# A change to a kernel

A Trainium2 kernel in Tile. Each change is traced through the code before it is run; then its result is given, and at the end why.

## The inputs

From the reference program:

~~~python
D_MODEL = 1024
BATCH = 1
SEQ = 256
DEPTH = 2
GRID_W = 64
CTX_LEN = 256
HEAD_DIM = 64
A_HEADS = 8
A_KV_HEADS = 2
B_HEADS = 8
NB_KH_MAX = 8
NB_KW = 16
C_HEADS = 16
C_KV_HEADS = 2
C_WINDOW = 128
Q_BLOCK = 128
D_FF = 2816
CONV_W = 3
ROPE_THETA = 10000.0
LN_EPS = 1e-5
RMS_EPS = 1e-6
NEG = -1e30
DN_ALPHA = (2 * DEPTH) ** 0.25
DN_BETA = (8 * DEPTH) ** -0.25
N_EVEN = (DEPTH + 1) // 2
N_ODD = DEPTH // 2
A_Q = A_HEADS * HEAD_DIM
A_KV = A_KV_HEADS * HEAD_DIM
B_W = B_HEADS * HEAD_DIM
EVEN_IN = A_Q + 2 * A_KV + 3 * B_W
EVEN_MIX = A_Q + B_W
C_Q = C_HEADS * HEAD_DIM
C_KV = C_KV_HEADS * HEAD_DIM
ODD_IN = C_Q + 2 * C_KV
ODD_MIX = C_Q
EPS = 1e-6
CONV_CH = 512
CONV_WIDTH = 31
N_HEADS = 8
V_DIM = 2 * HEAD_DIM
QK_W = N_HEADS * 2 * HEAD_DIM
ATTN_W = N_HEADS * V_DIM
ROPE_BASE = 10000.0
POOL_CH = 512
POOL_WINDOWS = (2, 4, 8, 16)
POOL_GROUP = POOL_CH // len(POOL_WINDOWS)
N_BRANCH = 3
D_FF_2 = -(-(8 * D_MODEL) // (3 * 256)) * 256
N_MOD = 6
COL_A = 0
def setup_inputs(seed=0):
    out = dict(first_inputs(seed))
    for name, value in second_inputs(seed + 1).items():
        if name != "x":
            out[name + "_2"] = value
    return out
def setup_inputs(seed=0):
    import zlib
    import numpy as np
    out = dict(_drawn_inputs(seed))
    spreads = {}
    factors = {'ctx': 4.601,
     'ada_b': 5.574,
     'ev_q_gain': 8.0,
     'ev_k_gain': 8.0,
     'ev_rpb': 8.0,
     'od_sink': 8.0,
     'ffn_conv_b': 8.0,
     'g_pre_mix_2': 6.291,
     'g_post_mix_2': 6.661,
     'b_gate_2': 8.0,
     'conv_b_2': 8.0,
     'conv_ln_g_2': 8.0,
     'conv_ln_b_2': 8.0,
     'lam_q1_2': 8.0,
     'lam_k1_2': 8.0,
     'lam_q2_2': 3.695,
     'lam_k2_2': 4.314,
     'subln_g_2': 8.0,
     'g_pre_ffn_2': 5.025,
     'g_post_ffn_2': 7.005}
    for name, (base, spread) in spreads.items():
        noise = np.random.default_rng([zlib.crc32(name.encode()), seed]).standard_normal(out[name].shape)
        drawn = base * np.exp(spread * noise) if base else spread * noise
        out[name] = __import__('jax').numpy.asarray(drawn.astype(out[name].dtype))
    for name, factor in factors.items():
        out[name] = (out[name] * factor).astype(out[name].dtype)
    return out
~~~

## The kernel

This version passes the check below. Parts that the changes do not touch are left out, as marked.

~~~python
import math
from contextlib import ExitStack
import concourse.bass as bass
import concourse.tile as tile
from concourse import mybir
from concourse.masks import make_identity
F32 = mybir.dt.float32
F32R = mybir.dt.float32r
BF16 = mybir.dt.bfloat16
AF = mybir.ActivationFunctionType
ALU = mybir.AluOpType
AX = mybir.AxisListType.X
PSUM = bass.MemoryType.PSUM
P = 128
D = 1024
NFF = 22
ALPHA = 4 ** 0.25
NEG = -1e30
def swap16(ap):
    return ap.rearrange("p n (a b c) -> p n a b c", a=2, b=2)
class Stream:
    LOADS, SPLITS = 4, 2
    def __init__(self, b, pool_l):
        self.b, self.pool_l = b, pool_l
        self.items, self.raw, self.hl = [], {}, {}
# ... lines 26 to 36 stand in the diff
class Builder:
    def __init__(self, tc, A, out, cut=None):
        self.tc, self.nc, self.A, self.out, self.cut = tc, tc.nc, A, out, cut
        self.uid = 0
    def mark(self, label):
        pass
    def nm(self, s):
        self.uid += 1
        return f"{s}_{self.uid}"
    def pool(self, st, name, space=None, side=None):
        kw = {} if space is None else {"space": space}
        if side is not None:
            kw["side"] = side
        return st.enter_context(self.tc.tile_pool(name=self.nm(name), bufs=1, **kw))
    def setup(self, st):
        nc, A = self.nc, self.A
        self.cp = self.pool(st, "const")
        self.wp = self.pool(st, "weights")
        self.xp = self.pool(st, "xp")
        self.ps = None
        self.dp = self.pool(st, "dram", bass.MemoryType.DRAM)
        cp = self.cp
        self.idn = cp.tile([P, P], F32, name="idn")
        make_identity(nc, self.idn)
        self.idr = cp.tile([P, P], F32R, name="idr")
        nc.vector.tensor_copy(self.idr, self.idn)
        self.idb = cp.tile([P, P], BF16, name="idb")
        nc.vector.tensor_copy(self.idb, self.idn)
        self.mhalf = cp.tile([P, 8], F32, name="mhalf")
        nc.vector.memset(self.mhalf, -0.5)
        self.modT = {}
        self.gate = {}
        self.cs = {}
        for blk in (1, 2):
            c = cp.tile([P, 8, 2], F32, name=f"c{blk}")
            nc.scalar.dma_start(c, A[f"c{blk}"])
            s = cp.tile([P, 8, 32], F32, name=f"cs{blk}")
            nc.gpsimd.memset(s, 0.0)
            nc.scalar.activation(s[:, :, 0:2], c, AF.Silu)
            self.cs[blk] = s
    def phase(self, st, mm, ax, o=0):
        st = st.enter_context(ExitStack())
        old = self.ps
        self.ps = (self.pool(st, "ps", PSUM), {"mm": mm, "ax": ax, "o": o})
        def back():
            self.ps = old
        st.callback(back)
    def psum(self, tag, dt=F32):
        pool, bufs = self.ps
        return pool.tile([P, 512], dt, tag=tag, name=self.nm(tag), bufs=bufs[tag])
    def wload(self, ap, n):
        w = self.wp.tile([P, 1024], F32, tag="wr", name=self.nm("wr"), bufs=4)
        self.nc.sync.dma_start(w[:, :n], ap)
        return w
    def wsplit(self, w, n, pool_l=False):
        nc, wp = self.nc, self.wp
        h = wp.tile([P, 1024], F32R, tag="wh", name=self.nm("wh"), bufs=3)
        l = wp.tile([P, 1024], F32R, tag="wl", name=self.nm("wl"), bufs=3)
        nc.scalar.copy(h[:, :n], w[:, :n])
        eng = nc.gpsimd if pool_l else nc.vector
        eng.tensor_tensor(l[:, :n], w[:, :n], h[:, :n], ALU.subtract)
        return h, l
    def wget(self, ap, n, pool_l=False):
        return self.wsplit(self.wload(ap, n), n, pool_l)
    def mm(self, o, s, m, start, stop):
        self.nc.tensor.matmul(o, s, m, start=start, stop=stop, skip_group_check=True)
    def mm3(self, o, sh, sl, mh, ml, start, stop):
        self.mm(o, sh, mh, start, False)
        self.mm(o, sh, ml, False, False)
        self.mm(o, sl, mh, False, stop)
    def ada(self, key, blk, w, b):
# ... lines 108 to 113 left out
        items = []
        for m in (1, 0, 2, 4, 3, 5):
# ... lines 116 to 127 left out
            def bias(_, m=m, st=st):
# ... lines 129 to 134 left out
            def turn(_, m=m, st=st):
# ... lines 136 to 143 left out
            for k in range(8):
                items.append((w[k * P:(k + 1) * P, m * D:(m + 1) * D], lambda wt, f=prod, k=k: f(wt, k=k)))
            items.append((None, bias))
            items.append((None, turn))
        return items
    def run_ada(self, items, n):
        for _ in range(n):
            if items:
                ap, f = items.pop(0)
                f(None if ap is None else self.wload(ap, D))
    def stream_ada(self, ws, items, n):
        res = []
        for _ in range(n):
            if items:
                ap, f = items.pop(0)
                if ap is None:
                    res.append(lambda f=f: f(None))
                else:
                    i = ws.add(ap, D, split=False)
                    res.append(lambda f=f, i=i: f(ws.get(i)))
        return res
    def bcast(self, pool, ap, tag, bufs=1):
# ... lines 166 to 171 left out
    def small(self, shape, tag, bufs=4):
# ... lines 173 to 198 left out
    def AB(self, gT, bT, sh, sc):
# ... lines 200 to 203 left out
        if bT is None:
# ... lines 205 to 210 left out
    def new_hT(self):
        self.hH = [self.xp.tile([P, 2, 512], F32R, tag="hH", name=self.nm("hH"), bufs=4) for _ in range(4)]
        self.hL = [self.xp.tile([P, 2, 512], F32R, tag="hL", name=self.nm("hL"), bufs=4) for _ in range(4)]
# ... lines 214 to 222 left out
        a, b = ab
        c0 = seg * 256
        for kp in range(4):
            pt = self.psum("ax")
            pv = pt.rearrange("p (k t) -> p k t", k=2)
            for kk in range(2):
                k = 2 * kp + kk
                for i in range(2):
                    nc.tensor.transpose(pv[:, kk, i * P:(i + 1) * P], z[i][:, k * P:(k + 1) * P], self.idn)
            hf = pool.tile([P, 2, 256], F32, tag="hf", name=self.nm("hf"), bufs=2)
            for kk in range(2):
                k = 2 * kp + kk
                nc.scalar.activation(hf[:, kk, :], pv[:, kk, :], AF.Identity, bias=b[:, seg, k:k + 1], scale=a[:, seg, k:k + 1])
            self.split(self.hH[kp][:, :, c0:c0 + 256], self.hL[kp][:, :, c0:c0 + 256], hf)
    def rhs(self, k, c0, c1):
        return self.hH[k // 2][:, k % 2, c0:c1], self.hL[k // 2][:, k % 2, c0:c1]
    def mmT(self, units, stat, tiles, ncol, lag=0, pool_l=False, pack=False):
        if pack:
            two = [self.psum("mm") for _ in range(len(tiles) // 2)]
            banks = {t: two[i // 2][:, (i % 2) * 256:(i % 2) * 256 + 256] for i, t in enumerate(tiles)}
        else:
            banks = {t: self.psum("mm") for t in tiles}
        nk = sum(len(u[1]) for u in units)
        first = {t: not pack or i % 2 == 0 for i, t in enumerate(tiles)}
        done = {t: 0 for t in tiles}
        def step(t, w, kcs):
            h, l = w
            for i, k in enumerate(kcs):
                sh, sl = stat(k, t)
                done[t] += 1
                o = banks[t][:, :ncol]
                wh, wl = h[:, i * ncol:(i + 1) * ncol], l[:, i * ncol:(i + 1) * ncol]
                self.mm(o, sh, wh, first[t], False)
                self.mm(o, sh, wl, False, False)
                self.mm(o, sl, wh, False, done[t] == nk)
                first[t] = False
        lat = [t for t in tiles if t < 2]
        cx = [t for t in tiles if t >= 2]
        held = []
        for ap, kcs in units:
            w = self.wget(ap, len(kcs) * ncol, pool_l)
            for t in lat:
                step(t, w, kcs)
            held.append((w, kcs))
            if len(held) > lag:
                w2, k2 = held.pop(0)
                for t in cx:
                    step(t, w2, k2)
        for w2, k2 in held:
            for t in cx:
                step(t, w2, k2)
        return banks
    def mmF(self, o, w, off, n, rhs):
        h, l = w
        for i in range(n):
            mh, ml = rhs(i)
            c = off + i * P
            self.mm3(o, h[:, c:c + P], l[:, c:c + P], mh, ml, i == 0, i == n - 1)
    def chunks(self, ws, units, stat, tiles, ncol, banks, pack=False):
        nk = sum(len(k) for _, k in units)
        ids = [(ws.add(ap, len(kcs) * ncol), kcs) for ap, kcs in units]
        done = {t: 0 for t in tiles}
        def chunk(ui, i, t):
            if ui == 0:
                if pack:
                    if i % 2 == 0:
                        banks["_"] = self.psum("mm")
                    banks[t] = banks["_"][:, (i % 2) * 256:(i % 2) * 256 + 256]
# ... lines 291 to 297 stand in the diff
                wh, wl = h[:, j * ncol:(j + 1) * ncol], l[:, j * ncol:(j + 1) * ncol]
                self.mm(o, sh, wh, done[t] == 0 and (not pack or i % 2 == 0), False)
# ... lines 300 to 306 stand in the diff
            while len(pend) <= d:
                pend.append([])
            pend[d].append(f)
        def entry(fs):
            def run():
                for f in fs:
# ... lines 313 to 325 stand in the diff
                while extra and (ne - len(extra)) * len(flat) < ne * (i + 1):
                    entry([extra.pop(0)])
            lead = gr["lead"]
            for i, f in enumerate(gr["trs"]):
# ... lines 330 to 336 stand in the diff
            ready[g] = min(ready[g], len(main))
        return main, ready
    def weave(self, main, slots, ready, tick=None):
        def step(i):
            main[i]()
            if tick is not None:
                tick(i)
        n = {}
        for g, _ in slots:
            n[g] = n.get(g, 0) + 1
        groups = sorted(n)
        seen = dict.fromkeys(groups, 0)
        i, last = 0, 0
        for g, f in slots:
            later = [ready[x] for x in groups if x > g]
            end = max(later[0] if later else len(main), ready[g])
            last = max(last, ready[g] + (seen[g] + 0.5) * (end - ready[g]) / n[g])
            seen[g] += 1
            while i < len(main) and i < last:
                step(i)
                i += 1
            f()
        while i < len(main):
            step(i)
            i += 1
    def unit_slots(self, units):
        n = len(units)
        plan = ((("S", 0), ("Fb", 3)), (("V", 2), ("Fc", 3)), (("N", 0), ("T", 1), ("F2", 3)))
        slots, g = [], 0
        for i in range(n + 3):
            if i < n:
                g = max(g, units[i][0])
            for slot in plan:
                fs = [units[i - d][1][s] for s, d in slot if 0 <= i - d < n and s in units[i - d][1]]
                if fs:
                    def run(fs=fs):
                        for f in fs:
                            f()
                    slots.append((g, run))
        return slots
    def rope(self, pool, o, src, cosT, sinT, n):
        nc = self.nc
        t2 = pool.tile([P, n, 64], F32, tag=f"rope2{n}", name=self.nm("rope2"), bufs=2)
        nc.vector.tensor_tensor(o, src, cosT, ALU.mult)
        sv, ov, tv = swap16(src), swap16(t2), swap16(sinT)
        for i in range(2):
            nc.vector.tensor_tensor(ov[:, :, :, i, :], sv[:, :, :, 1 - i, :], tv[:, :, :, i, :], ALU.mult)
        nc.gpsimd.tensor_tensor(o, o, t2, ALU.add)
    def stack_h(self, q_st, k_st, fq, fk, nk, scale=None):
        nc = self.nc
        if q_st is not None:
            if scale is None:
                nc.scalar.copy(q_st[:, :, 0, :], fq)
            else:
                nc.scalar.mul(q_st[:, :, 0, :], fq, scale)
        if k_st is not None:
            nc.scalar.copy(k_st[:, :, 0:2, :], fk.rearrange("p n (o d) -> p n o d", o=1).broadcast_to([P, nk, 2, 64]))
    def stack_l(self, q_st, k_st, fq, fk, nk, scale=None):
        nc = self.nc
        if q_st is not None:
            if scale is None:
                nc.vector.tensor_tensor(q_st[:, :, 1, :], fq, q_st[:, :, 0, :], ALU.subtract)
            else:
                nc.vector.scalar_tensor_tensor(q_st[:, :, 1, :], fq, scale, q_st[:, :, 0, :], ALU.mult, ALU.subtract)
        if k_st is not None:
            fb = fk.rearrange("p n (o d) -> p n o d", o=1).broadcast_to([P, nk, 2, 64])
            nc.vector.tensor_tensor(k_st[:, :, 2:4, :], fb, k_st[:, :, 0:2, :], ALU.subtract)
    def tr_stack(self, dst, srcs, eng):
# ... lines 405 to 407 left out
        for i, s in enumerate(srcs):
# ... lines 409 to 413 left out
    def tr_p(self, pool, srcs):
        nc = self.nc
        pt = self.psum("ax")
        for i, s in enumerate(srcs):
# ... lines 418 to 423 left out
    def exp_p(self, pool, banks, nm, sm):
        ps = []
        for i, b in enumerate(banks):
# ... lines 427 to 435 left out
    def unit1(self, pool, q, ks, ctx, vs, o, first, last, close, extra=None, sink=None):
        nc = self.nc
        st = {}
        def S():
# ... lines 440 to 443 left out
            else:
                bs = [self.psum("ax") for _ in range(2)]
            c = slice(256, 512) if ctx else slice(0, 512)
            for i in range(2):
                self.mm(bs[i], q(i), ks[0][:, c], True, False)
                if extra is not None:
                    extra(bs[i], i)
# ... lines 451 to 456 left out
            if sink is not None:
                nc.vector.tensor_scalar(nm, nm, sink[1], None, ALU.min)
            st["p"], st["sm"] = self.exp_p(pool, bs, nm, sm), sm
            if sink is not None:
                st["e"] = self.small([P, 2], "psk", 8)
                nc.scalar.activation(st["e"], nm, AF.Exp, bias=sink[0], scale=1.0)
        def N():
            sm = st["sm"]
            if sink is not None:
# ... lines 466 to 468 left out
            for i in range(2):
                p = st["p"][i]
                if sink is not None:
# ... lines 472 to 478 left out
        def V():
            if first:
# ... lines 481 to 483 left out
            for k in range(n):
                H, L = st["pt"][k // 2]
                c = slice((k % 2) * 256, (k % 2) * 256 + 256)
                vh, vl = vs(k)
                self.mm(ob, vh, H[:, c], first and k == 0, False)
                self.mm(ob, vh, L[:, c], False, False)
                self.mm(ob, vl, H[:, c], False, last and k == n - 1)
            if last:
                close(ob)
        return {"S": S, "N": N, "T": T, "V": V}
    def vecs(self, name, n, pool=None):
        t = (pool or self.cp).tile([P, n], F32, name=self.nm(name))
        self.nc.scalar.dma_start(t, self.A[name])
        return t
    def b1_start(self):
        nc, A = self.nc, self.A
        mod = self.modT["b1l0"]
        a = self.small([P, 2, 8], "A", 2)
        nc.vector.tensor_scalar(a, mod[1], 1.0, None, ALU.add)
        b = mod[0]
        self.new_hT()
        with ExitStack() as st:
            pool = self.pool(st, "start")
            xts = []
            for kp in range(4):
                xt = pool.tile([P, 2, 512], F32, name=self.nm("xT"))
                nc.sync.dma_start(xt, A["xT"][kp])
                xts.append(xt)
            for kp in range(4):
                hf = pool.tile([P, 2, 512], F32, tag="hfs", name=self.nm("hfs"), bufs=2)
                for kk in range(2):
                    k = 2 * kp + kk
                    for seg in range(2):
                        sl = slice(seg * 256, seg * 256 + 256)
                        nc.scalar.activation(hf[:, kk, sl], xts[kp][:, kk, sl], AF.Identity,
                                             bias=b[:, seg, k:k + 1], scale=a[:, seg, k:k + 1])
                self.split(self.hH[kp], self.hL[kp], hf)
    def hstat(self, k, t):
        return self.rhs(k, t * P, (t + 1) * P)
    def yT_tiles(self, pool, T):
        self.yT = [pool.tile([P, T], F32, name=self.nm("yT")) for _ in range(8)]
    def y_split(self, pool, T):
        self.yH = [pool.tile([P, T], F32R, name=self.nm("yH")) for _ in range(8)]
        self.yL = [pool.tile([P, T], F32R, name=self.nm("yL")) for _ in range(8)]
        for c in range(8):
            self.nc.scalar.copy(self.yH[c], self.yT[c])
            self.nc.vector.tensor_tensor(self.yL[c], self.yT[c], self.yH[c], ALU.subtract)
    def even_mixer(self, pool, ada):
        nc, A = self.nc, self.A
        T = 512
        rc = pool.tile([P, 2, 64], F32, name="rc")
        rs = pool.tile([P, 2, 64], F32, name="rs")
        nc.gpsimd.dma_start(rc, A["rope_c"])
        nc.gpsimd.dma_start(rs, A["rope_s"])
        gq = pool.tile([P, 2, 2, 64], F32, name="gq")
        nc.gpsimd.dma_start(gq, A["qk_gain"].rearrange("(o a) b d -> o a b d", o=1).broadcast_to([P, 2, 2, 64]))
        nc.vector.tensor_scalar(gq[:, 0], gq[:, 0], 0.125, None, ALU.mult)
        gain = pool.tile([P, 5, 64], F32, name="gain5")
        gcos = pool.tile([P, 2, 5, 64], F32, name="gcos5")
        gsin = pool.tile([P, 2, 5, 64], F32, name="gsin5")
        for h in range(5):
            w = 0 if h < 4 else 1
            nc.gpsimd.tensor_copy(gain[:, h, :], gq[:, w, 0, :])
            for t in range(2):
                nc.gpsimd.tensor_tensor(gcos[:, t, h, :], gq[:, w, 0, :], rc[:, t, :], ALU.mult)
                nc.gpsimd.tensor_tensor(gsin[:, t, h, :], gq[:, w, 1, :], rs[:, t, :], ALU.mult)
        tiles = [0, 1, 2, 3]
        ws = Stream(self, True)
        def group(g):
            isA = g < 2
# ... lines 554 to 576 stand in the diff
                    ss = self.small([P, 5], "ss")
                    nc.vector.reduce_sum(ss, sq, axis=AX)
                    sv = self.small([P, 5], "sv")
                    nc.vector.tensor_scalar(sv, ss, 1.0 / 64, 1e-6, ALU.mult, ALU.add)
                    G["sr", t] = self.small([P, 5], "sr")
                    self.rpow(G["sr", t], sv, 5)
                    nc.scalar.copy(G["v"][:, t, 0, 64:128], banks[t][:, 320:384])
                def e2():
                    src = banks[t][:, 0:320].rearrange("p (n d) -> p n d", d=64)
                    nc.vector.tensor_tensor(G["v"][:, t, 1, 64:128], banks[t][:, 320:384], G["v"][:, t, 0, 64:128], ALU.subtract)
                    tn = pool.tile([P, 5, 64], F32, tag="tn", name=self.nm("tn"), bufs=2)
                    nc.vector.tensor_tensor(tn, src, G["sr", t].rearrange("p (n o) -> p n o", o=1).broadcast_to([P, 5, 64]), ALU.mult)
                    f = pool.tile([P, 5, 64], F32, tag="f", name=self.nm("f"), bufs=2)
                    if t < 2:
                        self.rope(pool, f, tn, gcos[:, t], gsin[:, t], 5)
                    else:
                        nc.gpsimd.tensor_tensor(f, tn, gain, ALU.mult)
                    G["f", t] = f
                def e3():
                    stack(t)
                    f = G["f", t]
                    self.stack_h(G["q", t], G["k", t], f[:, 0:4], f[:, 4:5], 1)
                    self.stack_l(G["q", t], G["k", t], f[:, 0:4], f[:, 4:5], 1)
                return [(0, e1), (2, e2), (4, e3)]
            def evB(t):
                def srcs():
                    b = banks[t]
                    return [b[:, i * P:(i + 1) * P].rearrange("p (n d) -> p n d", d=64) for i in range(3)]
# ... lines 605 to 610 stand in the diff
                    nc.scalar.copy(vd(0), fv)
                def e2():
                    fq, fk, fv = srcs()
                    self.stack_l(G["q", t], G["k", t], fq, fk, 2, 0.125)
                    nc.vector.tensor_tensor(vd(1), fv, vd(0), ALU.subtract)
                return [(0, e1), (1, e2)]
            def tr(key, h, var):
                d = pool.tile([P, T], F32R, tag="sT", name=self.nm("sT"), bufs=12)
                self.tr_stack(d, [G[key, t][:, h, 2 * var:2 * var + 2, :].rearrange("p a d -> p (a d)") for t in tiles], (h + var) % 2)
                G[key + "T", h, var] = d
            trs = []
            for h in range(nk):
                trs += [lambda h=h: (tr("k", h, 0), tr("k", h, 1))]
            for h in range(0, nq, 2):
                trs += [lambda h=h: (tr("q", h, 0), tr("q", h + 1, 0))]
            gr = {"rows": rows, "evs": [(evA if isA else evB)(t) for t in tiles], "trs": trs, "lead": 4 if isA else 3}
            units = []
            for hp in range(nq // 2):
                for seg in range(2):
                    o = {}
                    for hi in range(2):
                        units.append((g, self.even_unit(pool, G, g, hp, hi, seg, o)))
            return gr, units
        groups, units = [], []
        for g in range(6):
            gr, un = group(g)
            gr["extra"] = self.stream_ada(ws, ada, 0 if g == 0 else 8)
            groups.append(gr)
            units += un
        last = self.stream_ada(ws, ada, 100)
        main, ready = self.main_stream(groups)
        main += last
        with self.tc.manual_schedule():
            self.weave(main, self.unit_slots(units), ready)
    def even_unit(self, pool, G, g, hp, hi, seg, o):
        nc, A = self.nc, self.A
        isA = g < 2
        h = 2 * hp + hi
        chunk = g * 2 + hp if isA else 4 + (g - 2)
        def vs(k):
            c = 64 - 64 * hi if isA else 128 * hi
            return G["v"][:, 2 * seg + k, 0, c:c + P], G["v"][:, 2 * seg + k, 1, c:c + P]
        def close(ob):
            nc.scalar.copy(self.yT[chunk][:, seg * 256:seg * 256 + 256], ob)
        extra = None
        bias = {}
        if not isA and seg == 0:
            def extra(S, i):
                self.mm(S[:, 0:256], self.idn, bias["t"][:, i, :], False, False)
        class Keys:
            def __getitem__(s, var):
                return G["kT", 0 if isA else h, var]
        u = self.unit1(pool, lambda i: G["qT", h, 0][:, seg * 256 + i * P:seg * 256 + (i + 1) * P], Keys(), seg == 1, vs, o,
                       hi == 0, hi == 1, close, extra)
        if extra is not None:
            S = u["S"]
            def S2():
                bias["t"] = pool.tile([P, 2, 256], F32, tag="bias", name=self.nm("bias"), bufs=2)
                nc.gpsimd.dma_start(bias["t"], A["nb_bias"][(g - 2) * 2 + h])
                S()
            u["S"] = S2
        return u
    def odd_mixer(self, pool, ada):
        nc, A = self.nc, self.A
        rc = pool.tile([P, 2, 64], F32, name="rc1")
        rs = pool.tile([P, 2, 64], F32, name="rs1")
        rcq = pool.tile([P, 2, 64], F32, name="rcq1")
        rsq = pool.tile([P, 2, 64], F32, name="rsq1")
# ... lines 679 to 694 left out
        ws = Stream(self, True)
# ... lines 696 to 698 left out
        rows = self.chunks(ws, [(A["od_kv"][u], [4 * u + i for i in range(4)]) for u in range(2)], self.hstat, [0, 1, 2, 3], 256, kb, True)
# ... lines 700 to 724 left out
        groups = [{"rows": rows, "evs": [ev_kv(t) for t in range(4)], "lead": 3,
                   "trs": [lambda h=h: (trk(h, 0), trk(h, 1)) for h in range(2)]}]
# ... lines 727 to 729 left out
        units = []
        for gg in range(4):
            g = gg // 2
            qb = {}
            rows = self.chunks(ws, [(A["od_q"][gg, u], [4 * u + i for i in range(4)]) for u in range(2)], self.hstat, [0, 1], 256, qb, True)
# ... lines 735 to 749 left out
            groups.append({"rows": rows, "evs": [ev_q(t) for t in range(2)], "lead": 3, "trs": [lambda hp=hp, f=trq: f(hp) for hp in range(2)],
                           "extra": self.stream_ada(ws, ada, 0 if gg == 0 else 10)})
            for hp in range(2):
                o = {}
                for hi in range(2):
# ... lines 755 to 763 left out
                    units.append((gg + 1, self.unit1(pool, lambda i, gg=gg, hp=hp, hi=hi: G["qT", gg, hp][:, hi, i * P:(i + 1) * P],
                                                     Keys(), False, vs, o, hi == 0, hi == 1, close, ex, (sink[:, h:h + 1], nsink[:, h:h + 1]))))
        tail = self.stream_ada(ws, ada, 10)
        main, ready = self.main_stream(groups)
        main += tail
        with self.tc.manual_schedule():
            self.weave(main, self.unit_slots(units), ready)
    def resid1(self, pool, t, half, bank, gate, first):
# ... lines 772 to 776 left out
        if first:
# ... lines 778 to 780 left out
    def ln1(self, pool, seg, g_bc, b_bc, ab):
# ... lines 782 to 789 left out
        if ab is not None:
            self.to_hT(pool, seg, zs, ab)
        for i, t in enumerate((2 * seg, 2 * seg + 1)):
# ... lines 793 to 796 left out
    def b1_out(self, w, tiles, key, l):
        self.mark(f"out1{l}")
        with ExitStack() as st:
            pool = self.pool(st, "chain")
            segs = sorted({t // 2 for t in tiles})
# ... lines 802 to 806 left out
            self.y_split(pool, len(tiles) * P)
            for nb in range(2):
                banks = self.mmT([(w[nb, u], [2 * u, 2 * u + 1]) for u in range(4)], self.ystat, tiles, 512,
                                 lag=2 if nb else 0)
                for t in tiles:
# ... lines 812 to 816 left out
    def ffn(self, blk, l, T, key, ada, finish):
        nc, A = self.nc, self.A
        w_up, w_dn = A[f"up{blk}{l}"], A[f"dn{blk}{l}"]
        tiles = [0, 1, 2, 3] if T == 512 else [0, 1]
        nseg = T // 256
        with ExitStack() as st:
# ... lines 823 to 862 left out
            def units(kh, nb):
# ... lines 864 to 868 left out
            if T == 512:
                for kh in range(2):
# ... lines 871 to 874 left out
                    for nb in range(2):
                        banks = self.mmT(units(kh, nb), gstat, tiles, 512, lag=2 if kh and nb else 0)
                        for t in tiles:
                            evac(t, nb, banks[t], kh)
            else:
# ... lines 880 to 883 left out
                for nb in range(2):
                    banks = self.mmT(units(0, nb) + units(1, nb), gstat, tiles, 512)
                    for t in tiles:
# ... lines 887 to 890 left out
    def b1_ffn(self, l, T, ada, nxt):
        key = f"b1l{l}"
        segs = range(T // 256)
        def finish(pool):
            gts = {r: self.gate_bc(pool, key, 1, r, f"gbc{r}") for r in segs}
            g_bc = self.bcast(pool, self.A["ln_g"][l, 1:2], "lng")
            b_bc = self.bcast(pool, self.A["ln_b"][l, 1:2], "lnb")
            lng, lnb = self.vecs(f"ln_gT{l}1", 8), self.vecs(f"ln_bT{l}1", 8)
            def evac(t, nb, bank, kh):
                self.resid1(pool, t, nb, bank, gts[t // 2], kh == 0)
            def end():
                ab = None
                if nxt is not None:
                    ab = self.AB(lng, lnb, self.modT[nxt][0], self.modT[nxt][1])
                    self.new_hT()
                for s in segs:
                    self.ln1(pool, s, g_bc, b_bc, ab)
            return evac, end
        self.ffn(1, l, T, key, ada, finish)
    def rms_hT(self, pool, segs, gT, sh, sc):
        nc = self.nc
        ab = self.AB(gT, None, sh, sc)
        for s in segs:
            zs = []
            for t in (2 * s, 2 * s + 1):
                mv = self.stats(self.x[t])
                r = self.rstd_rms(mv, 1e-6)
                z = pool.tile([P, D], F32, tag="z", name=self.nm("z"), bufs=2)
                nc.vector.tensor_scalar(z, self.x[t], r, None, ALU.mult)
                zs.append(z)
            self.to_hT(pool, s, zs, ab)
    def post2(self, pool, t, y, gg):
        nc = self.nc
        mv = self.stats(y)
        r = self.rstd_rms(mv, 1e-6)
        nc.vector.scalar_tensor_tensor(y, y, r, gg, ALU.mult, ALU.mult)
        nc.vector.tensor_tensor(self.x[t], self.x[t], y, ALU.add)
    def gg_bc(self, pool, key, which, segs, row):
        nc = self.nc
        gp = self.bcast(pool, row, "gpost")
        res = {}
        for r in segs:
            g = self.gate_bc(pool, key, which, r, f"gbc{r}")
            nc.gpsimd.tensor_tensor(g, g, gp, ALU.mult)
            res[r] = g
        return res
    def b2_attn(self, pool, l, T, yT, lam, ws, pre, post, taps, rate):
        nc, A = self.nc, self.A
        full = T == 512
        tb = {}
        for nme in ("c", "s"):
            tb[nme] = pool.tile([P, 2, 64], F32, name=self.nm("r" + nme))
            nc.gpsimd.dma_start(tb[nme], A["rope_" + nme])
        def rt(nme, t, n):
            return tb[nme][:, t, :].rearrange("p (o d) -> p o d", o=1).broadcast_to([P, n, 64])
        sg = self.vecs(f"subln{l}", 1, pool)
        lam_init = 0.8 - 0.6 * math.exp(-0.3 * l)
        sg2 = pool.tile([P, 1], F32, name=self.nm("sg2"))
        nc.vector.tensor_scalar(sg2, sg, 1.0 - lam_init, None, ALU.mult)
        tiles = [0, 1, 2, 3]
        qs = {}
        def head(h):
            banks, qb, G = {}, {}, {}
            rows = []
            if full:
                rows = self.chunks(ws, [(A[f"qkv{l}"][h, u], [2 * u, 2 * u + 1]) for u in range(4)], self.hstat, tiles, 384, banks)
            else:
                if h % 2 == 0:
                    rows = self.chunks(ws, [(A[f"q{l}"][h // 2, u], [4 * u + i for i in range(4)]) for u in range(2)], self.hstat, [0, 1], 256, qb, True)
                    r2 = self.chunks(ws, [(A[f"kv{l}"][h, u], [4 * u + i for i in range(4)]) for u in range(2)], self.hstat, tiles, 256, banks, True)
                    c0 = r2[0][0]
                    def qev():
                        for t in range(2):
                            qs[t] = pool.tile([P, 256], F32, tag="qf", name=self.nm("qf"), bufs=4)
# ... lines 965 to 970 stand in the diff
            ko = P if full else 0
            def n64(ap):
                return ap.rearrange("p (n d) -> p n d", d=64)
            def ev(t):
                hasq = full or t < 2
                lat = t < 2
                def begin():
                    if t % 2 == 0:
                        G["v", t // 2] = pool.tile([P, 2, 256], F32R, tag=f"v{t}", name=self.nm("v"), bufs=2 if full else 3)
                    G["k", t] = pool.tile([P, 2, 4, 64], F32R, tag="kst", name=self.nm("kst"), bufs=4)
                    if hasq:
                        G["q", t] = pool.tile([P, 2, 2, 64], F32R, tag="qst", name=self.nm("qst"), bufs=4)
                def e1():
                    begin()
                    b = banks[t]
                    if lat:
                        f = pool.tile([P, 4, 64], F32, tag="f", name=self.nm("f"), bufs=2)
                        G["f", t] = f
                        if full:
                            self.rope(pool, f, n64(b[:, 0:256]), rt("c", t, 4), rt("s", t, 4), 4)
                        else:
                            o = (h % 2) * P
                            self.rope(pool, f[:, 0:2], n64(qs[t][:, o:o + P]), rt("c", t, 2), rt("s", t, 2), 2)
                            self.rope(pool, f[:, 2:4], n64(b[:, 0:P]), rt("c", t, 2), rt("s", t, 2), 2)
                    else:
                        if hasq:
                            self.stack_h(G["q", t], None, n64(b[:, 0:P]), None, 0, 0.125)
                        self.stack_h(None, G["k", t], None, n64(b[:, ko:ko + P]), 2)
                    nc.scalar.copy(G["v", t // 2][:, t % 2, 0:P], b[:, ko + P:ko + 2 * P])
                def e2():
                    b = banks[t]
                    nc.vector.tensor_tensor(G["v", t // 2][:, t % 2, P:2 * P], b[:, ko + P:ko + 2 * P], G["v", t // 2][:, t % 2, 0:P], ALU.subtract)
                    if not lat:
                        if hasq:
                            self.stack_l(G["q", t], None, n64(b[:, 0:P]), None, 0, 0.125)
                        self.stack_l(None, G["k", t], None, n64(b[:, ko:ko + P]), 2)
                def e3():
                    if lat:
                        self.stack_h(G["q", t], G["k", t], G["f", t][:, 0:2], G["f", t][:, 2:4], 2, 0.125)
                def e4():
                    if lat:
                        self.stack_l(G["q", t], G["k", t], G["f", t][:, 0:2], G["f", t][:, 2:4], 2, 0.125)
                return [(0, e1), (1, e2), (2, e3), (3, e4)]
            def tr(key, i, var):
                ts_ = tiles if key == "k" or full else tiles[:2]
                d = pool.tile([P, 512], F32R, tag="sT", name=self.nm("sT"), bufs=10)
                self.tr_stack(d[:, :len(ts_) * P], [G[key, t][:, i, 2 * var:2 * var + 2, :].rearrange("p a d -> p (a d)") for t in ts_], (i + var) % 2)
                G[key + "T", i, var] = d
            trs = [lambda i=i: (tr("k", i, 0), tr("k", i, 1)) for i in range(2)] + [lambda: (tr("q", 0, 0), tr("q", 1, 0))]
            gr = {"rows": rows, "evs": [ev(t) for t in tiles], "trs": trs, "lead": 3}
            us = []
            st = {}
            us += [self.unit2(pool, h, G, t, st, yT, lam, sg2) for t in range(2)]
            if full:
                us.append(self.unit2(pool, h, G, None, {}, yT, lam, sg2))
            return gr, [(h, u) for u in us]
        groups, units = [], []
        for h in range(8):
            gr, un = head(h)
            groups.append(gr)
            units += un
        main, ready = self.main_stream(groups)
        n = len(pre)
        main = pre + main + post(ws)
        due = [0.0]
        def tick(i):
            if i > n:
                due[0] += rate
# ... lines 1039 to 1041 left out
        with self.tc.manual_schedule():
            self.weave(main, self.unit_slots(units), {g: r + n for g, r in ready.items()}, tick)
    def unit2(self, pool, h, G, t, sh, yT, lam, sg2):
        nc = self.nc
        st = {}
        ctx = t is None
        its = (0, 1) if ctx else (t,)
        def S():
# ... lines 1050 to 1053 left out
            if not ctx:
                nm = self.small([P, 2], "pnm", 8)
                bs = [self.psum("ax") for _ in range(2)]
# ... lines 1057 to 1104 left out
        def V():
# ... lines 1106 to 1108 left out
            for j, i in enumerate(its):
# ... lines 1110 to 1179 left out
    def glu_items(self, ws, l, cb, s0, s1):
# ... lines 1181 to 1183 left out
        def prod(c, cc, i):
            o = self.psum("mm")
            self.mmF(o[:, :T], ws.get(i), 0, 8, lambda k: self.rhs(k, s0 * 256, s1 * 256))
# ... lines 1187 to 1192 left out
        for c in range(4):
            for cc in (c + 4, c):
                i = ws.add(self.A[f"glu{l}"][cc], 1024)
# ... lines 1196 to 1209 left out
    def pool_items(self, ws, l, T, cb):
# ... lines 1211 to 1213 left out
        def prod(gi, i):
# ... lines 1215 to 1218 left out
            self.mmF(o[:, :T], ws.get(i), 0, 8, lambda k: self.rhs(k, 0, T))
            nc.scalar.copy(pd[:, :, 8:264], o[:, :T].rearrange("p (s t) -> p s t", t=256))
            cb["pd"].append(pd)
        return [lambda gi=gi, i=ws.add(self.A[f"wp{l}"][gi], 1024): prod(gi, i) for gi in range(4)]
    def b2_mixer(self, l, T, cb, sc, ws, pre, rate):
# ... lines 1224 to 1226 left out
        tiles = list(range(2 * nseg))
        with ExitStack() as sy:
            yp = self.pool(sy, "ymix", side="right")
            lam = self.lam_scalar(yp, l)
            yT = [yp.tile([P, T], F32, name=self.nm("yT")) for _ in range(8)]
            self.mark(f"attn2{l}")
            taps = self.conv_taps(cb, nseg)
            with ExitStack() as st:
                self.phase(st, *((4, 3, 1) if T == 512 else (3, 4, 1)))
                self.b2_attn(self.pool(st, "att2"), l, T, yT, lam, ws, pre, lambda ws: self.pool_items(ws, l, T, cb), taps, rate)
            with ExitStack() as st:
                self.phase(st, 5, 3)
                mp = self.pool(st, "merge")
                m = [mp.tile([P, T], F32, name=self.nm("m")) for _ in range(8)]
# ... lines 1241 to 1244 left out
                with ExitStack() as st2:
# ... lines 1246 to 1248 left out
                    mH = [pool2.tile([P, T], F32R, name=self.nm("mH")) for _ in range(8)]
                    mL = [pool2.tile([P, T], F32R, name=self.nm("mL")) for _ in range(8)]
                    for c in range(8):
                        self.split(mH[c], mL[c], m[c])
                    ys = [pool2.tile([P, D], F32, name=self.nm("ym")) for _ in tiles]
                    for nb in range(2):
                        banks = self.mmT([(A[f"wo{l}"][nb, u], [2 * u, 2 * u + 1]) for u in range(4)],
                                         lambda k, t: (mH[k][:, t * P:(t + 1) * P], mL[k][:, t * P:(t + 1) * P]), tiles, 512,
                                         lag=2 if nb else 0)
                        for t in tiles:
# ... lines 1259 to 1265 left out
    def b2_branches(self, st, mp, l, T, nseg, yT, m, sy, cb, taps):
        nc, A = self.nc, self.A
        bg = self.vecs(f"b_gate{l}", 24, mp)
        mix, cc, at = [], [], []
# ... lines 1270 to 1288 left out
        with ExitStack() as st2:
# ... lines 1290 to 1298 left out
            def hook(oc):
# ... lines 1300 to 1303 left out
                for _ in range(12):
                    next(taps, None)
            branch(1, "wyb", 8, at, hook)
            for _ in taps:
# ... lines 1308 to 1315 left out
    def pg(self, pool, nme, T, dt=F32, bufs=None):
        if bufs is None:
# ... lines 1318 to 1384 left out
    def b2_ffn(self, l, T, ada, last):
# ... lines 1386 to 1388 left out
        def finish(pool):
            gg = self.gg_bc(pool, key, 1, segs, A["g_post_ffn"][l:l + 1])
            ys = [pool.tile([P, D], F32, name=self.nm("yf")) for _ in range(2 * len(segs))]
# ... lines 1392 to 1414 left out
    def build(self, start=0):
        nc, A, cut = self.nc, self.A, self.cut
        with ExitStack() as st:
# ... lines 1418 to 1471 left out
            ws = Stream(self, True)
# ... lines 1473 to 1477 left out
            self.b2_mixer(0, 512, cb, sc, ws, self.glu_items(ws, 0, cb, 0, 2), 0.5)
# ... lines 1479 to 1488 left out
            ws = Stream(self, True)
            self.b2_mixer(1, 256, cb, sc, ws, self.glu_items(ws, 1, cb, 0, 1), 0.8)
# ... lines 1491 to 1495 left out
def _host(i):
    import numpy as np
    c = np.ascontiguousarray
    a = {k: np.asarray(v) for k, v in i.items()}
# ... lines 1500 to 1597 left out
def kernel(**inputs):
# ... lines 1599 to 1601 left out
    arrays = {f"in_{k}": np.ascontiguousarray(v) for k, v in _host(inputs).items()}
    nc = bacc.Bacc("TRN2", target_bir_lowering=False, num_devices=1)
    A = {k[3:]: nc.dram_tensor(k, v.shape, mybir.dt.from_np(v.dtype), kind="ExternalInput").ap() for k, v in arrays.items()}
# ... lines 1605 to 1609 left out
~~~

## The check

Each version is built for the chip and then run in the instruction-level simulator with its race detector on. The run must end, and the outputs must be finite and agree with the reference within bounds. A version can fail by a data race, a semaphore race, a deadlock, NaN or inf, wrong values, a read of memory that it has not written, or a refusal by the build. The simulator fills memory that was never written with NaN and refuses most reads of bytes that still belong to an earlier tile. Tile gives a tile its slot at its first write; tiles of one tag take their slots in the order in which the code first writes them, while other ready work may be reordered; a deadlock over slots is found when the kernel is built.

## Change 1, to the kernel above

~~~diff
--- before.py
+++ after.py
@@ -26,11 +26,11 @@
     def add(self, ap, n, split=True):
         self.items.append((ap, n, split))
         return len(self.items) - 1
-    def get(self, i):
+    def get(self, i, ahead=SPLITS):
         for j in range(i, min(i + self.LOADS, len(self.items))):
             if j not in self.raw:
                 self.raw[j] = self.b.wload(self.items[j][0], self.items[j][1])
-        for j in range(i, min(i + self.SPLITS + 1, len(self.items))):
+        for j in range(i, min(i + ahead + 1, len(self.items))):
             if j not in self.hl and self.items[j][2]:
                 self.hl[j] = self.b.wsplit(self.raw[j], self.items[j][1], self.pool_l)
         return self.hl[i] if self.items[i][2] else self.raw[i]
@@ -291,7 +291,7 @@
                 else:
                     banks[t] = self.psum("mm")
             wid, kcs = ids[ui]
-            h, l = ws.get(wid)
+            h, l = ws.get(wid, 1 if pair and ui == len(units) - 1 and i < len(tiles) - 1 else Stream.SPLITS)
             o = banks[t][:, :ncol]
             for j, k in enumerate(kcs):
                 sh, sl = stat(k, t)
@@ -300,7 +300,12 @@
                 self.mm(o, sh, wl, False, False)
                 done[t] += 1
                 self.mm(o, sl, wh, False, done[t] == nk)
-        return [[(lambda ui=ui, i=i, t=t: chunk(ui, i, t)) for i, t in enumerate(tiles)] for ui in range(len(units))]
+        n, nt = len(units), len(tiles)
+        pair = n == 4
+        order = [(u, i) for u in range(n - 2 if pair else n) for i in range(nt)]
+        if pair:
+            order += [(u, i) for i in range(nt) for u in (n - 2, n - 1)]
+        return [[lambda u=u, i=i: chunk(u, i, tiles[i]), i if u == n - 1 else None] for u, i in order]
     def main_stream(self, groups):
         main, ready, pend = [], {}, []
         def later(d, f):
@@ -313,13 +318,11 @@
                     f()
             main.append(run)
         for g, gr in enumerate(groups):
-            flat = [c for r in gr["rows"] for c in r]
-            nt = len(gr["evs"])
+            flat = gr["rows"]
             extra = list(gr.get("extra", ()))
             ne = len(extra)
-            for i, c in enumerate(flat):
-                t = i - (len(flat) - nt)
-                if t >= 0:
+            for i, (c, t) in enumerate(flat):
+                if t is not None:
                     for d, f in gr["evs"][t]:
                         later(d, f)
                 entry([c] + (pend.pop(0) if pend else []))
@@ -330,7 +333,7 @@
                 later(lead + i, f)
             ready[g] = len(main) + lead + len(gr["trs"]) + 1 if gr["trs"] else 0
             if g + 1 < len(groups):
-                ready[g] += sum(1 for _ in groups[g + 1].get("extra", ())) * (lead + len(gr["trs"])) // max(1, sum(len(r) for r in groups[g + 1]["rows"]))
+                ready[g] += sum(1 for _ in groups[g + 1].get("extra", ())) * (lead + len(gr["trs"])) // max(1, len(groups[g + 1]["rows"]))
         while pend:
             entry(pend.pop(0))
         for g in ready:
@@ -554,23 +557,22 @@
             nq, nk = (4, 1) if isA else (2, 2)
             banks, G = {}, {}
             rows = self.chunks(ws, [(A["ev_w"][g, u], [2 * u, 2 * u + 1]) for u in range(4)], self.hstat, tiles, 384, banks)
-            first = rows[-1][0]
             def begin():
-                v = pool.tile([P, 4, 2, 256], F32R, tag="v", name=self.nm("v"), bufs=2)
+                v = pool.tile([P, 4, 2, 256], F32R, tag="v", name=self.nm("v"), bufs=3)
                 if isA:
                     nc.gpsimd.memset(v[:, :, :, 0:64].bitcast(F32), 0.0)
                     nc.gpsimd.memset(v[:, :, :, 128:192].bitcast(F32), 0.0)
                 else:
                     nc.gpsimd.memset(v[:, :, :, 64:192].bitcast(F32), 0.0)
                 G["v"] = v
-                first()
-            rows[-1][0] = begin
             def stack(t):
                 stk = pool.tile([P, 768], F32R, tag="stk", name=self.nm("stk"), bufs=4)
                 G["q", t] = stk[:, 0:nq * P].rearrange("p (n a d) -> p n a d", a=2, d=64)
                 G["k", t] = stk[:, nq * P:768].rearrange("p (n a d) -> p n a d", a=4, d=64)
             def evA(t):
                 def e1():
+                    if t == 0:
+                        begin()
                     src = banks[t][:, 0:320].rearrange("p (n d) -> p n d", d=64)
                     sq = pool.tile([P, 5, 64], F32, tag="sq", name=self.nm("sq"), bufs=2)
                     nc.scalar.activation(sq, src, AF.Square)
@@ -605,6 +607,8 @@
                 def vd(i):
                     return G["v"][:, t, i, :].rearrange("p (a d) -> p a d", d=64)[:, 0::3, :]
                 def e1():
+                    if t == 0:
+                        begin()
                     fq, fk, fv = srcs()
                     stack(t)
                     self.stack_h(G["q", t], G["k", t], fq, fk, 2, 0.125)
@@ -965,6 +969,7 @@
                             nc.scalar.copy(qs[t], qb[t])
                         c0()
                     r2[0][0] = qev
+                    rows = [[c, None] for c, _ in rows]
                     rows += r2
                 else:
                     rows = self.chunks(ws, [(A[f"kv{l}"][h, u], [4 * u + i for i in range(4)]) for u in range(2)], self.hstat, tiles, 256, banks, True)
~~~

### Trace

1. The diff, hunk by hunk.
 - `Stream.get`: split look-ahead becomes the parameter `ahead`, default `SPLITS` = 2. Tags `wh`, `wl` (3 slots), `wr` (4 slots).
 - `chunk`: passes `ahead` = 1 for the last unit of a 4-unit group, except on the last tile.
 - `chunks` return: flat list of `[fn, mark]`; for 4 units the last two are interleaved per tile.
 - `main_stream`: evacuations start where the mark is set; the `ready` denominator is `len(rows)`.
 - `even_mixer`: `v` goes from 2 to 3 slots; `begin` moves into `e1` of tile 0.
 - `b2_attn`: marks of the `q` rows are cleared.

2. Order by hand, 4 units, 4 tiles. Entries 0-3 are u0 on t0..t3 and 4-7 are u1. Then come 8 (u2,t0), 9 (u3,t0), 10 (u2,t1), 11 (u3,t1), 12, 13, 14 (u2,t3), 15 (u3,t3). Each bank still receives u0, u1, u2, u3 in order, so `done[t] == 0` starts once and `done[t] == nk` stops at u3. Marks sit at 9, 11, 13, 15, where each tile's sum is complete. `chunk` is first in its entry and `e1` follows. For 2 units `pair` is false, and the order and marks equal the earlier last `nt` chunks.

3. Do u2 and u3 stay alive in 3 `wh` slots?
 - Group without extras: `get(u2)` at 8 splits u2, u3 and the next u0; u1 ended at 7. `get(u3)` at 9, 11, 13 with `ahead` 1 covers u3 and the next u0: still three. At 15 it splits the next u1 into u2's slot, and u2's last matmul was emitted at 14. Three slots suffice.
 - Raw tiles: `get(u3)` at 9 loads the next u2 into the fourth-last `wr` slot, whose tile u2 was split long before.

4. Do the ada extras break that? `get(e)` keeps the default look-ahead. With 16 chunks and 8 extras, extra k runs after entry 2k. e6 (after 12) covers e6, e7 and the next u0: live u2, u3, u0. e7 (after 14) also splits the next u1, and u2 has just had its last matmul. If 20 of the 60 items were consumed before (the caller is left out), groups 1 to 4 all end in two loading extras. The bias and turn items do not call `get`. The fit is exact, with no spare slot.

5. The list shape for other callers. `c0 = r2[0][0]` is the first function, and `r2[0][0] = qev` replaces it in the pair before enumeration. `rows = [[c, None] for c, _ in rows]` removes the q marks, so `gr["evs"][t]` fires once per tile. The new denominator counts the same chunks as `sum(len(r) ...)`. The odd mixer's printed calls have 2 units; its lines between are left out. `ahead=SPLITS` resolves in the class body after `LOADS, SPLITS = 4, 2`.

6. PSUM. Tile 0's bank is now released sooner. Tile 3's `e2` in group A is at entry 17, and the next group's fourth bank is first written at 19, as in the old order. Evacuation of t0 overlaps PE work on other `mm` tiles. The Trainium skill's PSUM page says collisions are per bank and quadrant; each tile here is a whole bank, so the earlier reads touch a different bank.

7. `v` in `even_mixer`. Who writes it before the first read? `begin` runs in `e1` with `t == 0`, entry 9, before any `G["v"]` use in `e1` or `e2` of tiles 0..3. The memsets go through a `F32` bitcast and stay on Pool in SBUF, legal as before. Group A zeroes columns 0-63 and 128-191, and values go to 64-127; slices reach column 191 at most. Group B zeroes 64-191 and copies fill the rest. Allocation is three entries earlier, and the third slot moves the wait back to group g-3. Growth is 4·2·256·4 = 8192 bytes per partition; several pool sizes are left out, so no total can be formed.

8. Other short tags in `even_mixer`. `f` for t0 is written at 11 and read at 13; t1's at 13, t2's at 15: two slots hold. `stk` for tile 0 is taken at 13 (A) or 9 (B), while the previous group's transposes come at 4-6 or 3-5 of this group. That closes by spacing.

9. `b2_attn` at T = 512: `v0`, `v2` keep 2 slots, but their writes move from 12 to 9 and from 14 to 13. Is head h-2's `V` emitted late enough to matter? `ready` is 16g+23 and in the steady state each head has 9 slots over 16 entries.
 - `V` of unit t1 of h-2 falls at 16h+7+1.5·16/9 = 16h+9.67, straight after entry 9. The `v0` copy on ScalarE then waits for a `V` emitted just behind it. That unit's T and the preceding Fb were emitted earlier, so no visible dependency of that `V` sits behind the copy on ScalarE.
 - `V` of the context unit is at 16h+15, after entry 14. The old `v2` copy at entry 14 was already ahead of it, by one step; now at 13 the copy also precedes the S/Fb slot at 13.2 and entry 14.

10. Does that close a loop? PE between the copy and `V` runs S and (u2,t3). S needs two `ax` banks whose readers were emitted by 11.4; u2's split is long done. DVE's `e2` waits for the copy, but comes after S's printed position. A cycle would need Fb to free the single `o` bank by a ScalarE operation queued behind the copy. The F stages and the evacuation in `V` are left out, so this remains a possible deadlock, not a shown one.

11. `kst` and `qst` of tile 0 are first written at entry 11: the previous head's transposes are at entries 3-5, so four slots hold. `f` has two latent tiles per head. No new unordered access appears; Tile derives the waits.

12. Weighing. The printed lines hold: accumulation order, marks, slot counts and `v` initialisation. The riskiest new access is the fourth live weight split at entries 9-14, closed by `ahead` 1 until `i < len(tiles) - 1` fails. Remaining doubts are a slot deadlock at `v2` in the block-2 heads, then space for 8 KiB more. The forecast is that it passes.

Verdict before the run: it passes the check (chance of passing: 66 in 100).

### Result

The version passed the check.

## Why change 1 passed

A near version deadlocked:

~~~text
DeadlockException: Deadlock detected!
Tile v_436_1884 (needed by I-1885, InstMemset from kernel.py::566) is waiting for a slot of tag 'v' of pool 'att_59' (bufs=2); all of that tag's slots are held by v_158_730, v_308_1328.
Tile wr_462_2013 (needed by I-2014, InstDMACopy from kernel.py::89) is waiting for a slot of tag 'wr' of pool 'weights_2' (bufs=4); all of that tag's slots are held by wr_387_1662, wr_433_1866, wr_442_1912, wr_451_1962.
If the tiles on a line above must be live at the same time, raise bufs= for their tag or give some of them another tag.
  line 1611, in kernel: with tile.TileContext(nc) as tc:
~~~

From that version to this one:

~~~diff
--- before.py
+++ after.py
@@ -559,5 +559,5 @@
             rows = self.chunks(ws, [(A["ev_w"][g, u], [2 * u, 2 * u + 1]) for u in range(4)], self.hstat, tiles, 384, banks)
             def begin():
-                v = pool.tile([P, 4, 2, 256], F32R, tag="v", name=self.nm("v"), bufs=2)
+                v = pool.tile([P, 4, 2, 256], F32R, tag="v", name=self.nm("v"), bufs=3)
                 if isA:
                     nc.gpsimd.memset(v[:, :, :, 0:64].bitcast(F32), 0.0)
~~~

The risk is where `begin()` now runs: in `e1` of tile 0, the first write of a group's `v`. The line that keeps it right is `bufs=3` on tag `v`.

By recount of the printed formulas, assuming eight extras in each group after the first, group 2's main entries start at 40. Chunk 9 follows five extras, so `begin` is entry 54. The last `V` of group 0 trails two trips behind in `unit_slots`. It is the fifth slot after `ready[1]` = 51, with `ready[2]` = 74 and 24 slots: 51 + 4.5·23/24 ≈ 55.3. The third `v` is therefore first written before group 0's last reader is emitted. With the old placement, chunk 12 (entry 58), that reader came first.

In the near run it is group 3's tile, `v_436_1884`, that waits, while `v_158_730` and `v_308_1328`, of groups 1 and 2, hold both slots. The memset is on Pool, where the subtraction of `wsplit` also runs under `Stream(self, True)`. Which queued instruction holds back the reader, and how `wr_462_2013` comes to wait too, the message does not say. With three slots the wait falls on group g-3. The deciding rule comes from the checker's slot rule and the message.

On a chip. No chip run of this version is shown, and a pass in the simulator leaves that open.

The trace in hindsight. The forecast was right. Step 7 decided it with "the third slot moves the wait back to group g-3", but it did not compute that two slots would have deadlocked, and step 12 named the fourth weight split as the riskiest access instead.

Step 7's "Allocation is three entries earlier" counts chunks only, 9 against 12, as step 2 numbers them; with the eight extras counted it is four main entries, 54 against 58 in group 2, and three only in group 0.

The result settles the space doubt of steps 7 and 12 and the possible deadlock at `v2` from steps 9 and 10, for this build. Step 4 rested on an assumed 20 consumed items, and step 10 on left-out F stages.

To carry over. When a tile's first write moves earlier in a hand-ordered, software-pipelined schedule, compute its entry against the emission point of the last reader of the tile whose slot it takes, counting interleaved extras and the readers' lag.
